# A change to a kernel

A Trainium2 kernel in Tile. Each change is traced through the code before it is run; then its result is given, and at the end why.

## The inputs

From the reference program:

~~~python
D_MODEL = 1024
BATCH = 1
SEQ = 1024
DEPTH = 1
DEC_BATCH = 1
DEC_SEQ = 32
PAST_LEN = 512
CHUNK = 64
H_A = 4
DK_A = 128
DV_A = 256
GATE_RANK = 16
GATE_TAU = 16.0
H_B = 8
HD_B = 64
BAND_CHUNKS = 8
REL_CLIP = 128
D_FF = 2816
CONV_W = 3
PLE_DIM = 256
EPS = 1e-6
QK_A = H_A * DK_A
V_A = H_A * DV_A
W_B = H_B * HD_B
REACH = BAND_CHUNKS * CHUNK
IN_SIZES = (QK_A, QK_A, V_A, V_A, GATE_RANK, W_B, W_B, W_B, D_MODEL, D_MODEL)
N_IN = sum(IN_SIZES)
kernel_name = 'hybrid_gla_chunkband_stream_step'
_drawn_inputs = setup_inputs
def setup_inputs(seed: int = 0) -> dict:
    key = jax.random.key(seed)
    ks = iter(jax.random.split(key, 32))
    nrm = lambda shape, scale: scale * jax.random.normal(next(ks), shape, jnp.float32)
    gain = lambda shape: 1.0 + nrm(shape, 0.01)
    lc = min(REACH, PAST_LEN)
    return {
        'x_prompt': nrm((BATCH, SEQ, D_MODEL), 1.0),
        'x_sample': nrm((DEC_BATCH, DEC_SEQ, D_MODEL), 1.0),
        'cache_attn_k': nrm((DEPTH, DEC_BATCH, lc, H_B, HD_B), 1.0),
        'cache_attn_v': nrm((DEPTH, DEC_BATCH, lc, H_B, HD_B), 1.0),
        'state_gla': nrm((DEPTH, DEC_BATCH, H_A, DK_A, DV_A), 1.0),
        'state_conv': nrm((DEPTH, DEC_BATCH, CONV_W - 1, D_FF), 1.0),
        'p_prompt': nrm((DEPTH, BATCH, SEQ, PLE_DIM), 1.0),
        'p_sample': nrm((DEPTH, DEC_BATCH, DEC_SEQ, PLE_DIM), 1.0),
        'g_pre_mix': gain((DEPTH, D_MODEL)),
        'w_in': nrm((DEPTH, D_MODEL, N_IN), D_MODEL ** -0.5),
        'w_a2': nrm((DEPTH, GATE_RANK, QK_A), GATE_RANK ** -0.5),
        'b_a2': nrm((DEPTH, QK_A), 0.1),
        'g_gla': gain((DEPTH, V_A)),
        'rel_bias': nrm((DEPTH, H_B, 2 * REL_CLIP + 1), 0.1),
        'w_br_a': nrm((DEPTH, V_A, D_MODEL), V_A ** -0.5),
        'w_br_b': nrm((DEPTH, W_B, D_MODEL), W_B ** -0.5),
        'w_out': nrm((DEPTH, D_MODEL, D_MODEL), D_MODEL ** -0.5),
        'g_post_mix': gain((DEPTH, D_MODEL)),
        'g_pre_ffn': gain((DEPTH, D_MODEL)),
        'w_up': nrm((DEPTH, D_MODEL, 2 * D_FF), D_MODEL ** -0.5),
        'conv_w': nrm((DEPTH, CONV_W, D_FF), CONV_W ** -0.5),
        'conv_b': nrm((DEPTH, D_FF), 0.02),
        'w_down': nrm((DEPTH, D_FF, D_MODEL), D_FF ** -0.5),
        'g_post_ffn': gain((DEPTH, D_MODEL)),
        'g_pre_ple': gain((DEPTH, D_MODEL)),
        'w_ple_gate': nrm((DEPTH, D_MODEL, D_MODEL), D_MODEL ** -0.5),
        'w_ple': nrm((DEPTH, PLE_DIM, D_MODEL), PLE_DIM ** -0.5),
        'g_post_ple': gain((DEPTH, D_MODEL)),
    }
def setup_inputs(seed=0):
    import zlib
    import numpy as np
    out = dict(_drawn_inputs(seed))
    spreads = {}
    factors = {'g_pre_mix': 3.649,
     'g_gla': 36.903,
     'rel_bias': 19.592,
     'g_post_mix': 35.787,
     'g_pre_ffn': 32.343,
     'conv_b': 21.021,
     'g_post_ffn': 196.482,
     'g_pre_ple': 193.336,
     'g_post_ple': 200.0,
     'cache_attn_k': 8.0,
     'cache_attn_v': 8.0,
     'state_conv': 4.205}
    for name, (base, spread) in spreads.items():
        noise = np.random.default_rng([zlib.crc32(name.encode()), seed]).standard_normal(out[name].shape)
        drawn = base * np.exp(spread * noise) if base else spread * noise
        out[name] = __import__('jax').numpy.asarray(drawn.astype(out[name].dtype))
    for name, factor in factors.items():
        out[name] = (out[name] * factor).astype(out[name].dtype)
    return out
~~~

## The kernel

This version passes the check below. Parts that the changes do not touch are left out, as marked.

~~~python
import contextlib
import itertools
import numpy as np
import concourse.bass as bass
import concourse.bacc as bacc
import concourse.tile as tile
from concourse import mybir
from concourse.bass_utils import run_bass_kernel_spmd
from concourse.masks import make_identity
F32 = mybir.dt.float32
F32R = mybir.dt.float32r
U8 = mybir.dt.uint8
AF = mybir.ActivationFunctionType
ALU = mybir.AluOpType
P = 128
D = 1024
KT = 8
NP = 1024
NS = 32
T = NP + NS
CHUNKS = ((0, 352), (352, 704), (704, 1056))
NC = len(CHUNKS)
# ... lines 23 to 45 left out
GA_DENSE = 4
# ... lines 47 to 87 left out
WS_ENG = (0, 0, 0, 0)
# ... lines 89 to 98 left out
def emit(tc, a):
    nc = tc.nc
    ve, ac, po, pe, dma = nc.vector, nc.scalar, nc.gpsimd, nc.tensor, nc.sync
# ... lines 102 to 106 left out
    def pool(name, bufs=1, side="left"):
        return tc.alloc_tile_pool(name=name, bufs=bufs, side=side, reuse_waits="tile")
    def tl(p, shape, dt=F32, tag=None, bufs=None):
        tag = tag or nm("t")
        kw = {} if bufs is None else {"bufs": bufs}
        return p.tile(list(shape), dt, name=nm(tag), tag=tag, **kw)
    psum = tc.alloc_tile_pool(name="psum", bufs=1, space=bass.MemoryType.PSUM, reuse_waits="tile")
    banks = [6, 2, 0]
    dram = tc.alloc_tile_pool(name="dram", bufs=1, space=bass.MemoryType.DRAM)
    def low(n):
        return tc.high_priority(offset=-n) if n else contextlib.nullcontext()
    def hp_if(f):
        return tc.high_priority() if f else contextlib.nullcontext()
    def repsum(spec):
        nonlocal psum
        psum.release()
        psum = tc.alloc_tile_pool(name=nm("psum"), bufs=1, space=bass.MemoryType.PSUM, reuse_waits="tile")
        banks[:] = spec
    def ps_mm():
        return tl(psum, [P, 512], tag="mm", bufs=banks[0])
    def ps_two():
        return tl(psum, [P, 2, 512], tag="two", bufs=banks[2])
    def ps_one():
        return tl(psum, [P, 512], tag="one", bufs=banks[1])
    cst = pool("cst")
    wp = pool("wp")
    ev = pool("ev0")
    evb = [4]
    def evt():
        return tl(ev, [P, T], tag="ev", bufs=evb[0])
# ... lines 137 to 148 left out
    def chunk(c):
        return slice(*CHUNKS[c])
# ... lines 151 to 159 left out
    def weights(src, eng=po, parts=1):
        raw = tl(wp, [P, KT, P], tag="raw", bufs=2)
        n = KT // parts
        for i in range(0, KT, n):
            dma.dma_start(raw[:, i : i + n], src[:, i : i + n])
        n = min(n, KT // 2)
        hi, lo = [], []
        with tc.high_priority():
            for i in range(0, KT, n):
                if i % (KT // 2) == 0:
                    hi.append(tl(wp, [P, KT // 2, P], F32R, tag="whi", bufs=4))
                    lo.append(tl(wp, [P, KT // 2, P], F32R, tag="wlo", bufs=4))
                b, d = slice(i, i + n), slice(i % 4, i % 4 + n)
                ac.activation(hi[-1][:, d], raw[:, b], AF.Copy)
                eng.tensor_tensor(lo[-1][:, d], raw[:, b], hi[-1][:, d], op=ALU.subtract)
        return hi, lo
# ... lines 176 to 186 left out
    def product(ps, hi, lo, blocks, xh, xl, first=True, last=True):
        n = len(blocks)
        for i, (b, kt) in enumerate(blocks):
            h, l = hi[b // 4][:, b % 4], lo[b // 4][:, b % 4]
            pe.matmul(ps, h, xh(kt), start=(first and i == 0), stop=False)
            pe.matmul(ps, h, xl(kt), start=False, stop=False)
            pe.matmul(ps, l, xh(kt), start=False, stop=(last and i == n - 1))
    def split_hi_lo(hi, lo, src):
        ac.activation(hi, src, AF.Copy)
        ve.tensor_tensor(lo, src, hi, op=ALU.subtract)
# ... lines 197 to 200 left out
        ps = ps_one()[:, :n]
# ... lines 202 to 215 left out
        ac.activation(y0, y0, AF.Exp, scale=-0.5)
        ve.tensor_tensor(t, y0, y0, op=ALU.mult)
        ve.scalar_tensor_tensor(t, t, -0.5, ps, op0=ALU.mult, op1=ALU.mult)
        ve.scalar_tensor_tensor(out, t, 1.5, y0, op0=ALU.add, op1=ALU.mult)
    def sum_squares(acc, i, src, eps_term, tmp, add=ve):
# ... lines 221 to 230 left out
    HT, HC = T // 2, T // 4
    one, two = slice(0, HT), slice(HT, T)
    HK = KT // 2
    up1, up2 = slice(0, HK), slice(HK, KT)
    def v2(t):
        return t.rearrange("p (j c) -> p j c", j=2)
    def ps_pair():
        return tl(psum, [P, 2, 512], tag="two", bufs=banks[2])
# ... lines 239 to 259 left out
    for kt in range(2):
        ac.dma_start(pin[:, kt, chunk(0)], a["p"][kt, :, chunk(0)])
    log_exp()
    def raw_load(src, parts=1):
        raw = tl(wp, [P, KT, P], tag="raw", bufs=2)
# ... lines 265 to 268 left out
    def raw_split(raw, p=wp, eng=ve, n=KT // 2, names=("whi", "wlo"), bufs=4):
        hi, lo = [], []
# ... lines 271 to 281 left out
        for kt in range(2):
# ... lines 283 to 288 left out
        for kt in range(2):
# ... lines 290 to 318 left out
        for j, ps in enumerate(ys[h.start][1]):
            ac.activation(y[:, j * HC : (j + 1) * HC], ps, AF.Ln)
        ac.activation(y, y, AF.Exp, scale=-0.5)
# ... lines 322 to 324 left out
        ve.tensor_tensor(t, y, y, op=ALU.mult)
        for j, ps in enumerate(parts):
            s = slice(j * HC, (j + 1) * HC)
            ve.scalar_tensor_tensor(t[:, s], t[:, s], -0.5, ps, op0=ALU.mult, op1=ALU.mult)
        ve.scalar_tensor_tensor(rs, t, 1.5, y, op0=ALU.add, op1=ALU.mult)
# ... lines 330 to 345 left out
        ve.tensor_tensor(l, raws[n], h, op=ALU.subtract)
# ... lines 347 to 365 left out
    S = {0: [lambda: p_split(1)], 2: [lambda: x_square(one, 0)], 3: [lambda: p_split(2), lambda: x_square(one, 1)],
# ... lines 367 to 374 left out
    for g, (n, c) in enumerate(PLE):
        s = chunk(c)
        hi, lo = wple[n // 4]
        ps = ps_mm()[:, : s.stop - s.start]
# ... lines 379 to 392 left out
    def plain_half(n, h, hook=lambda k: None):
        hi, lo = wfirst[n + 2]
# ... lines 395 to 402 left out
        for j, ps in enumerate(pss):
# ... lines 404 to 414 left out
        for j, ps in enumerate(pss):
# ... lines 416 to 494 left out
    d_ga = tl(dram, [8, P, T], tag="d_ga")
# ... lines 496 to 498 left out
    def in_strassen(n1, n2, f, d1, d2, gain=None):
        raw = early.pop("raw", None)
# ... lines 501 to 504 left out
        a11, a12, a21, a22 = raw[0][:, up1], raw[0][:, up2], raw[1][:, up1], raw[1][:, up2]
# ... lines 506 to 528 left out
        p1 = v2(tl(dq, [P, HT], tag="p1", bufs=1))
        q = v2(tl(dq, [P, HT], tag="c22", bufs=1))
        X = ps_pair()
# ... lines 532 to 538 left out
        s1 = plus(a21, a22, ALU.add)
        s2 = plus(s1, a11, ALU.subtract)
# ... lines 541 to 543 left out
        ve.tensor_tensor(c12, p1, Y_, op=ALU.add)
# ... lines 545 to 547 left out
        ve.tensor_tensor(q, p1, Z_, op=ALU.add)
# ... lines 549 to 551 left out
        s3 = plus(a11, a21, ALU.subtract)
        mul(Y, weight(s3), "t3", False, True)
        ve.tensor_tensor(c22, q, Y_, op=ALU.add)
        s4 = plus(a12, s2, ALU.subtract)
        mul(Z, weight(s4), "b22", False, True)
        ve.tensor_tensor(c12, c12, Z_, op=ALU.add)
# ... lines 558 to 562 left out
        ve.tensor_tensor(c21, p1, Y_, op=ALU.add)
# ... lines 564 to 581 left out
    def project(n, evac):
        hi, lo = weights(a["w_in"][n])
# ... lines 584 to 596 left out
    d_tb = tl(dram, [8, P, T], tag="d_tb")
# ... lines 598 to 603 left out
    B, HA, X, R, S = {}, {}, {}, {}, {}
# ... lines 605 to 652 left out
    tiles = gate_tiles[:1] + [t for hp in (1, 2, 3) for t in band_tiles(hp)] + head_tiles(0) + gate_tiles[1:2]
# ... lines 654 to 657 left out
    units = [(i, c) for i in range(FIRST) for c in range(NC)]
    units += [(FIRST + n, c) for n, c in ((0, 0), (1, 0), (0, 1), (1, 1), (0, 2), (1, 2))]
    fill = {"raw": {}, "w": {}, "at": 0, "load": 0, "split": 0, "now": None, "done": []}
    def load_tile():
        i = fill["load"]
        if i < len(tiles):
            fill["raw"][i] = tl(wp, [P, KT, P], tag="raw", bufs=2)
            dma.dma_start(fill["raw"][i], a["w_in" if i < FIRST else "w_br_b"][tiles[i][0]])
            fill["load"] += 1
    def split_tile():
        i = fill["split"]
        if i < fill["load"]:
            for half in range(2):
                split_half(half)
    def split_half(half):
        i = fill["split"]
        if i < fill["load"]:
            raw = fill["raw"][i][:, up2 if half else up1]
            h, l = [tl(wp, [P, HK, P], F32R, tag=t, bufs=4) for t in ("whi", "wlo")]
            split_hi_lo(h, l, raw)
# ... lines 678 to 682 left out
    def gate_rows(n2):
        for n in (2 * n2, 2 * n2 + 1):
            GB[n] = tl(bo, [P, T], tag=f"gb{n}") if n2 else evt()
            dma.dma_start(GB[n], d_gb[n])
    def times_gate(n, s, last):
        def evac(ps):
            ve.tensor_tensor(GB[n][:, s], ps, GB[n][:, s], op=ALU.mult)
            if last:
                dma.dma_start(d_tb[n], GB[n])
        return evac
    def unit_parts(i, c):
        hi, lo = fill["w"][i]
        s = chunk(c)
        if i < FIRST:
            jobs = [(KT, 0, xh, xl, lambda ps: tiles[i][1](ps, s))]
        else:
            jobs = [(KT // 2, n, OB["h"], OB["l"], times_gate(2 * tiles[i][0] + n, s, c == NC - 1)) for n in range(2)]
        at = 0
        for cnt, n, h, l, evac in jobs:
            ps = (ps_one if (i, c, n) == (FIRST + 1, NC - 1, 0) else ps_mm)()[:, : s.stop - s.start]
            for k in range(cnt):
                b = 4 * n + k
                wh, wl = hi[b // 4][:, b % 4], lo[b // 4][:, b % 4]
# ... lines 706 to 708 left out
                at += 1
                if k == cnt - 1:
                    fill["done"].append(lambda ps=ps, evac=evac: evac(ps))
                if at % 3 == 0:
                    yield
        yield
    def piece():
        if fill["now"] is None:
            if fill["at"] == len(units):
                return
            fill["now"] = unit_parts(*units[fill["at"]]), 0
        parts, n = fill["now"]
        next(parts)
        fill["now"] = (parts, n + 1) if n < 2 else None
        if n == 0:
            i, c = units[fill["at"]]
# ... lines 725 to 728 left out
        if n == 2:
            fill["at"] += 1
# ... lines 731 to 734 left out
    def band_constants():
        raw = tl(bp, [P, 640], tag="s", bufs=3)[:80, :512]
        mf = tl(bp, [P, 7, 64], tag="mf")
        po.memset(raw, 0.0)
# ... lines 739 to 743 left out
        for c in range(2):
            for l in range(7):
                yield
                m = 1 << l
                po.memset(mf[:, l], 1.0)
                v = mf[:, l].rearrange("p (n m) -> p n m", m=m)
                pat = [[-2 * m, 64 // m], [0, m]]
                po.affine_select(out=v, in_=v, pattern=pat, compare_op=ALU.is_ge, fill=0.0, base=(c - 1) * m, channel_multiplier=1)
                pat = [[2 * m, 64 // m], [0, m]]
                po.affine_select(out=v, in_=v, pattern=pat, compare_op=ALU.is_ge, fill=0.0, base=(2 - c) * m - 1, channel_multiplier=-1)
# ... lines 754 to 756 left out
    def band_loads(hp):
        d = B.setdefault(hp, {})
        d["kc"] = tl(bp, [P, 512], tag="kc")
        dma.dma_start(d["kc"], a["cache_k"][hp])
        d["cv"] = tl(bp, [P, 4, P], tag="cv")
        dma.dma_start(d["cv"], a["cache_v"][hp])
    def prepare(g):
        hp, hd = divmod(g, 2)
        d = B[hp]
        r = slice(64 * hd, 64 * hd + 64)
        o = slice(64 - 64 * hd, 128 - 64 * hd)
        if hd == 0:
            band_loads(hp)
        qs, kh, kl = [tl(bp, [P, w], F32R, tag=f"{x}{hd}") for x, w in (("qs", T), ("kh", T + 512), ("kl", T + 512))]
        vs = tl(bp, [P, 13, P], F32R, tag=f"vs{hd}")
        bias = tl(bp, [P, NS + 640], tag="bias", bufs=2)
        dma.dma_start(bias, a["rel"][2 * hp + hd])
        po.memset(bias[64:128, NS : NS + 64], NEG)
        po.memset(bias[0:64, NS + 576 : NS + 640], NEG)
        d[hd] = qs, kh, kl, vs, bias
        parts = [(slice(0, HT), d["k"][:, one]), (slice(HT, T), d["k"][:, two]), (slice(T, T + 512), d["kc"])]
# ... lines 778 to 793 left out
        ve.tensor_tensor(qs[o, one], d["q"][r, one], qs[r, one], op=ALU.subtract)
        dma.dma_start(kl[o].bitcast(F32), kl[r].bitcast(F32))
        yield
        ps = ps_one()
        for j in range(8):
            pe.transpose(ps[:, 64 * j : 64 * j + 64], d["v"][r, j * P : (j + 1) * P], ident[r, r])
        src = ps.rearrange("p (j f) -> p j f", f=64)
        ac.activation(vs[:, 0:8, r], src, AF.Copy)
        ve.tensor_tensor(qs[o, two], d["q"][r, two], qs[r, two], op=ALU.subtract)
        ve.tensor_tensor(vs[:, 0:8, o], src, vs[:, 0:8, r], op=ALU.subtract)
        yield
        ps = ps_one()
# ... lines 806 to 812 left out
    def band_head(hp, hd):
        r = slice(64 * hd, 64 * hd + 64)
        o = slice(64 - 64 * hd, 128 - 64 * hd)
        d = B.setdefault(hp, {})
        d["exp"] = []
        def probs(q0, nq, k0, w, b0):
            qs, kh, kl, vs, bias = d[hd]
# ... lines 820 to 823 left out
            for i in range(h):
                ks = slice(k0 + i * wh, k0 + (i + 1) * wh)
# ... lines 826 to 832 left out
            d["exp"].append(lambda: ac.activation(s, s, AF.Exp, scale=-1.0, bias=sm[:nq], accum_out=d["sums"][hd][:nq, q0 // P : q0 // P + 1]))
            return s
        def transposed(parts, nq, out):
# ... lines 836 to 838 left out
            tv = tp[: parts[0][2], : len(parts) * nq].rearrange("p (b q) -> p b q", q=nq)
            ac.activation(out[0], tv, AF.Copy)
            ve.tensor_tensor(out[1], tv, out[0], op=ALU.subtract)
# ... lines 842 to 845 left out
        def pair(t):
# ... lines 847 to 849 left out
            at = {(k, j): 2 * i + j for i, k in enumerate(both) for j in range(2)}
            at[use[1][-1], 1] = 9 if full else 2 * len(both) + 1
            if full:
                at[use[0][0], 0] = 8
            got = {}
            def first(j):
                w = len(use[j]) * P
                got[j] = probs((2 * t + j) * P, P, use[j][0] * P, w, 640 - w)
            def second(j):
                if j == 0:
                    for x in "hl":
                        got[x] = tl(bp, [P, 10, P], F32R, tag="pt", bufs=3)
                ks = both if full or j == 0 else list(use[1])
                a0 = at[ks[0], j]
                transposed([(got[j], (k - use[j][0]) * P, P) for k in ks], P, [got[x][:, a0 : a0 + 2 * len(ks) - 1 : 2] for x in "hl"])
                if j == 1 and full:
                    transposed([(got[0], 0, P), (got[1], 4 * P, P)], P, [got[x][:, 8:10] for x in "hl"])
            def third():
                vs = d[hd][3]
                ps = ps_one()
                work = [(k, 0, 2) for k in both] + [(k, j, j + 1) for j in range(2) for k in use[j] if k not in both]
                for i, (k, j0, j1) in enumerate(work):
                    a0 = at[k, j0]
                    for x in "hl":
                        pe.matmul(ps[:, j0 * P : j1 * P], vs[:, k], got[x][:, a0 : a0 + j1 - j0],
                                  start=(i == 0 and x == "h"), stop=(i == len(work) - 1 and x == "l"))
                gather(ps, 256, d["ob"][r, 256 * t : 256 * t + 256])
            return [(lambda: first(0), lambda: second(0), None), (lambda: first(1), lambda: second(1), third)]
        def sample():
            got = {}
            def first():
                got["s"] = probs(NP, NS, NP, 512 + NS, -NS)
            def second():
                p = got["p"] = tl(bp, [P, 10, P], F32R, tag="pt", bufs=3)
                transposed([(got["s"], NS + b * P, P) for b in range(4)], NS, [p[:, :4, x : x + NS] for x in (0, NS)])
                transposed([(got["s"], 0, NS)], NS, [p[:NS, 4:5, x : x + NS] for x in (0, NS)])
            def third():
                vs = d[hd][3]
                ps = ps_one()
                for k in range(5):
                    n = P if k < 4 else NS
                    pe.matmul(ps[:, : 2 * NS], vs[:n, 8 + k], got["p"][:n, k, : 2 * NS], start=(k == 0), stop=(k == 4))
                t = tl(bp, [P, 256], tag="ot", bufs=2)[r, : 2 * NS]
                ac.activation(t, ps[o, : 2 * NS], AF.Copy)
                ve.tensor_tensor(t, ps[r, : 2 * NS], t, op=ALU.add)
# ... lines 895 to 900 stand in the diff
        for t in d["sums"]:
            po.memset(t, 1.0)
    def band_end(hp):
        d = B[hp]
        for hd in range(2):
            ve.reciprocal(d["sums"][hd], d["sums"][hd])
        dma.dma_start(d_ob[hp], d["ob"])
        yield
        ps = ps_one()
        for hd in range(2):
            pe.transpose(ps[:9, hd * P : hd * P + P], d["sums"][hd], ident)
        inv = tl(bp, [P, 256], tag="ot", bufs=2)[:9]
        ac.activation(inv, ps[:9, : 2 * P], AF.Copy)
        dma.dma_start(d_inv[hp].rearrange("h (n q) -> n h q", q=P), inv.rearrange("n (h q) -> n h q", q=P))
        yield
    def decays(h):
        g = HA[h]
        b = ub = tl(gp, [P, T], tag="b", bufs=1) if h else evt()
        alr = (tl(ev, [P, T], F32R, tag="ev", bufs=evb[0]) if h else tl(bp, [P, T], F32R, tag="qs0"))[:80]
        ua = evt() if h else tl(bp, [P, T + 512], tag="kh0")[:, :T]
        po.dma_start(alr, d_alr)
        yield
        for c in range(NC):
            s = chunk(c)
# ... lines 925 to 929 left out
        ac.activation(ua, ua, AF.Exp, scale=-1.0)
        yield
        ac.activation(ua, ua, AF.Ln, bias=1.0)
        yield
        for n in range(9):
            s = slice(n * P, min(T, n * P + P))
# ... lines 936 to 957 left out
        bo, ps = blocks(both[:, 1], 1), g["ps"]
# ... lines 959 to 972 left out
    B[0] = {x: evt() for x in "kqv"}
    for i, x in enumerate("qkv"):
        dma.dma_start(B[0][x], d_b0[i])
    for x in "kv":
        dma.dma_start(a[f"o_{x}p"][0], B[0][x][:, 512:NP])
        dma.dma_start(a[f"o_{x}s"][0], B[0][x][:, NP:])
# ... lines 979 to 985 left out
    for i in range(18):
        if i >= 8:
            next(steps, None)
        flush()
        piece()
    WORK = [w for hp in range(4) for hd in range(2) for w in band_head(hp, hd)]
    NW = len(WORK) // 8
    end, made = iter(()), band_constants()
    for i in range(len(WORK) + SK + 1):
        g, j = divmod(i, NW)
        hp, hd = divmod(g, 2)
        if g < 8:
            if j == 0:
                if hd == 0:
                    band_sums(hp)
                steps = prepare(g + 1) if g < 7 else decays(0)
            if j == 3 and hd == 0:
                B[hp]["ob"] = evt()
            WORK[i][0]()
            B[hp]["exp"].pop()()
# ... lines 1006 to 1011 stand in the diff
            WORK[n][2]()
        if SK <= i < len(WORK) + SK:
            WORK[i - SK][1]()
        flush()
        if i % 2 or g == 8:
            piece()
        next(end, None)
        if n >= 0 and n % (2 * NW) == 2 * NW - 1:
            end = band_end(n // (2 * NW))
            next(end)
    flush()
    while fill["now"]:
        piece()
        flush()
    next(end)
    bp.release()
    repsum((2, 6, 0))
    d_oa = tl(dram, [8, P, T], tag="d_oa")
    gp = pool("gp")
    SEGS = [(0, 256), (256, 256), (512, 256), (768, 288)]
# ... lines 1032 to 1034 left out
    for t in scores:
        po.memset(t, 0.0)
    po.memset(scores_s, 0.0)
# ... lines 1038 to 1044 left out
        ps = ps_one()
# ... lines 1046 to 1050 left out
    def seg(u):
        h, s = divmod(u, 4)
# ... lines 1053 to 1056 left out
    def differences(u, ls):
        g, h, s, t0, nt = seg(u)
        b = g["b"]
        if ls[0] == 1:
            X[u] = tl(gp, [P, 8, 288], tag="x", bufs=2)
        x = X[u]
        for l in ls:
            m, w = 1 << l, level_width(l, nt)
            bv = b[:, 0, t0 : t0 + w]
            at, ref = [bass.AP(bv.tensor, bv.offset + o, [bv.ap[0], [2 * m, w // (2 * m)], [T + e, 2], [d, m]]) for o, e, d in ((0, m, 1), (m - 1, 0, 0))]
            ve.tensor_tensor(x[:, l - 1, :w].rearrange("p (n h m) -> p n h m", h=2, m=m), at, ref, op=ALU.subtract)
    def exponentials(u, ls):
        g, h, s, t0, nt = seg(u)
        x = X[u]
        for l in ls:
# ... lines 1072 to 1077 left out
            if l == 6:
                for o in range(0, 256, 64):
                    later, n = o // 64 % 2, (t0 + o) // P
                    d = (o + P) % 256 if later else o
                    ac.activation(x[:, 5, d : d + 64], g["b"][:, 0, t0 + o : t0 + o + 64], AF.Exp, scale=(-1.0 if later else 1.0) / TAU,
                                  bias=g["refs"][:, 9 + 8 * later + n : 10 + 8 * later + n])
# ... lines 1084 to 1088 left out
    def factors(u, ls):
        g, h, s, t0, nt = seg(u)
        x = X[u]
# ... lines 1092 to 1096 left out
                    ve.tensor_tensor(x[:, 6:8, 256:nt], x[:, 6:8, 256:nt], g["ps"][:, : 2 * NS].rearrange("p (a j) -> p a j", a=2), op=ALU.mult)
# ... lines 1098 to 1106 left out
    def level_bank(u, l):
        return R[u]["lo" if l < 4 else "hi"][:, 128 * (l % 4) : 128 * (l % 4) + 128]
    def level_start(u):
        g, h, s, t0, nt = seg(u)
        r = R.setdefault(u, {})
        r.update({"dg": ps_one(), "lo": ps_one(), "hi": ps_one()})
# ... lines 1113 to 1122 left out
    def level_products(u, between):
        g, h, s, t0, nt = seg(u)
        x = X[u]
# ... lines 1126 to 1146 left out
        ps = ps_one()[:, :P]
# ... lines 1148 to 1150 left out
    def key_turns(u):
# ... lines 1152 to 1154 left out
        for n, o, w in r["ns"]:
            pe.transpose(kp[:w, o : o + P], X[u][:, 6, o : o + w], ident)
    def key_copies(u):
        r = R[u]
        kt = r["kt"] = tl(gp, [P, 2, P], tag="kt", bufs=1)
        ac.activation(kt, r["kp"][:, :256].rearrange("p (c t) -> p c t", t=P), AF.Copy)
# ... lines 1161 to 1184 left out
    def updates(u):
# ... lines 1186 to 1188 left out
        for i in range(2):
            pe.matmul(up[:, 256 * i : 256 * i + 256], r["kt"][:, i], g["vt"][:, r["ns"][i][0]], start=True, stop=True)
# ... lines 1191 to 1203 left out
    def outputs(u):
        g, h, s, t0, nt = seg(u)
        r, x = R[u], X[u]
        ps = r["o"] = ps_one()
# ... lines 1208 to 1220 left out
    def rows(h, t0, nt):
        return slice(2 * h, 2 * h + 2), slice(None), slice(t0, t0 + nt)
# ... lines 1223 to 1236 left out
    def squares_a(u):
        r = R[u]
        parts = parts_of(u)
        v = r["sums"] = tl(gp, [P, 3], tag="sums", bufs=2)
        t = r["t"] = tl(gp, [P, 3, 256], tag="ot", bufs=1)
        if len(parts) > 2:
            po.memset(v, 1.0)
        for w, i, ps in parts:
# ... lines 1245 to 1247 left out
    def roots(u):
# ... lines 1249 to 1251 left out
        ac.activation(y, r["sums"][:, :n], AF.Ln)
        ac.activation(y, y, AF.Exp, scale=-0.5)
        v, rs = r["sums"][:, :n], tl(gp, [P, 3], tag="rs", bufs=2)[:, :n]
        ve.scalar_tensor_tensor(v, y, -0.5, v, op0=ALU.mult, op1=ALU.mult)
        ve.tensor_tensor(v, v, y, op=ALU.mult)
        ve.scalar_tensor_tensor(rs, v, 1.5, y, op0=ALU.add, op1=ALU.mult)
# ... lines 1258 to 1260 left out
        for w, i, ps in parts_of(u):
# ... lines 1262 to 1264 left out
        ps = r["ot"] = ps_one()
# ... lines 1266 to 1272 left out
    def results(u):
        g, h, s, t0, nt = seg(u)
        r = R.pop(u)
        X.pop(u)
# ... lines 1277 to 1280 left out
        dma.dma_start(d_oa[rows(h, t0, nt)].rearrange("j p t -> p j t"), o[:, :, :nt])
    HD = FT // 2
    d_ws = tl(dram, [4, 4, P, HD * P], tag="d_ws")
# ... lines 1284 to 1286 left out
    def weight_sum(i, m, at):
        x, y = WSUMS[i]
        po.dma_start(d_ws[i, m, 0:1, 0:1], at)
        po.dma_start(d_ws[i, m], x[m])
        po.dma_start(d_ws[i, m], y[m], accum_op=ALU.add)
# ... lines 1292 to 1298 left out
    next(chain)
    next(chain)
# ... lines 1301 to 1307 left out
    for f in chain:
        pass
# ... lines 1310 to 1315 left out
    while fill["at"] < 3 * 15 + 1:
        piece()
        flush()
    def branch_rows():
        both = tl(gp, [P, 5 * T // 2], tag="kq", bufs=2)[:, : 2 * T].rearrange("p (i t) -> p i t", i=2)
        OB["t"] = [both[:, 0], both[:, 1], evt(), evt()]
        r = tl(gp, [P, 9, 256], tag="vt", bufs=2).rearrange("p n v -> p (n v)")
        for k, t in enumerate(OB["t"]):
            dma.dma_start(t, d_ob[k])
            rb = r[:, k % 2 * T : k % 2 * T + T]
            for hd in range(2):
                dma.dma_start(rb[64 * hd : 64 * hd + 64], d_inv[k, hd, :T].partition_broadcast(64))
            yield
            ve.tensor_tensor(t, t, rb, op=ALU.mult)
    def branch_split(c):
        for k, t in enumerate(OB["t"]):
            h, l, t = OB["h"][:, k, chunk(c)], OB["l"][:, k, chunk(c)], t[:, chunk(c)]
# ... lines 1333 to 1337 left out
    need = [fill["at"] + n / 30 for n in range(82, 82 * 12 + 1, 82)]
    need += [3 * FIRST - (3 * FIRST - need[-1]) * n / 3 for n in (2, 1)]
    level_start(0)
    for u in range(16):
        h, s = divmod(u, 4)
        if s == 0:
            if h == 3:
                rows_times = branch_rows()
                next(rows_times, None)
# ... lines 1347 to 1351 left out
        weight_sum(h, s, X[u][0:1, 0, 0:1])
# ... lines 1353 to 1355 left out
        if s == 3:
            next(chain, None)
        def states():
# ... lines 1359 to 1363 left out
            if s == 3:
                next(chain, None)
# ... lines 1366 to 1392 left out
        if s == 3:
            next(chain, None)
# ... lines 1395 to 1409 left out
        if u >= 12:
            next(rows_times, None)
        flush()
        n = (5, 4, 2, 0)[s]
        steps_of(lambda: next(chain, None), n - n // 2)
# ... lines 1415 to 1417 left out
        steps_of(lambda: next(chain, None), n // 2)
        piece()
        if u == 14:
            while fill["at"] < 3 * FIRST:
                piece()
                flush()
            xp.release()
            key_copies(15)
            bo = pool("bo", side="right")
            for x in "hl":
                OB[x] = tl(bo, [P, 4, T], F32R, tag="b" + x)
            branch_split(0)
            split_tile()
            load_tile()
            gate_rows(1)
        roots(u)
        if u < 14 and fill["at"] + (fill["now"] or (0, 0))[1] / 3 < need[u]:
            piece()
        if u == 13:
            next(rows_times, None)
            gate_rows(0)
    flush()
    piece()
    flush()
    piece()
    flush()
    output_copies(15)
    output_turns(15)
    results(15)
    while fill["at"] < len(units):
        if fill["at"] == len(units) - 1 and fill["now"] is None:
            split_tile()
# ... lines 1450 to 1467 stand in the diff
            n = 2 * n2 + i
            g = evt()
# ... lines 1470 to 1503 stand in the diff
    zp = pool("zp", side="right")
    wo = pool("wo", side="right")
    def split_into(p, src, n, eng=ve):
        raw = tl(wp, [P, KT, P], tag="raw", bufs=2)
        dma.dma_start(raw, src)
        hi, lo = [], []
        for b in (slice(0, KT // 2), slice(KT // 2, KT)):
            hi.append(tl(p, [P, KT // 2, P], F32R, tag="ahi", bufs=n))
            lo.append(tl(p, [P, KT // 2, P], F32R, tag="alo", bufs=n))
            ac.activation(hi[-1], raw[:, b], AF.Copy)
            eng.tensor_tensor(lo[-1], raw[:, b], hi[-1], op=ALU.subtract)
        return hi, lo
    def pairs(t):
        return [t[:, k : k + 2] for k in range(0, KT, 2)]
    def newton(out, ps, tmp):
        y, t = [tl(tmp, [P, CW], tag=n, bufs=1) for n in ("y0", "y1")]
        ac.activation(y, ps, AF.Ln)
        ac.activation(y, y, AF.Exp, scale=-0.5)
        ve.tensor_tensor(t, y, y, op=ALU.mult)
        ve.scalar_tensor_tensor(t, t, -0.5, ps, op0=ALU.mult, op1=ALU.mult)
        ve.scalar_tensor_tensor(out, t, 1.5, y, op0=ALU.add, op1=ALU.mult)
    def squares(tmp, acc, i, src, later=False):
        if i == 0:
            ac.activation(acc, src, AF.Square)
            return None
        sq = tl(tmp, [P, 2, CW], tag="sq", bufs=2 if tmp is zp else 1)
        ac.activation(sq, src, AF.Square)
# ... lines 1531 to 1535 left out
        if later:
# ... lines 1537 to 1541 left out
    def norm_steps(tmp, c, z, acc, g, resid, keep, g_next, dst, spill=None, used=(CW,) * 4):
        s = chunk(c)
# ... lines 1544 to 1558 left out
        nres = 4 if tmp is zp else 2
        def load(i):
            res.append(tl(tmp, [P, 2, CW], tag="res", bufs=nres))
            dma.dma_start(res[i], both(resid, i))
        def times(i, g, r):
            if g is None:
# ... lines 1565 to 1568 left out
        for i in range(nres):
            load(i)
# ... lines 1571 to 1576 left out
        for i in range(KT // 2):
# ... lines 1578 to 1581 left out
            if len(res) < KT // 2:
                load(len(res))
            po.dma_start(both(keep, i), zs[i])
# ... lines 1585 to 1597 left out
        for i in range(KT // 2):
            times(i, g_next, rstd(s))
            if spill is not None:
                po.dma_start(both(spill, i), zs[i])
# ... lines 1602 to 1613 left out
    def norm_part(count):
        for i in range(count):
            next(norm, None)
    def out_weights(n):
        if n < KT:
            wout[n] = weights(a["w_out"][n], ve) if n < 2 else split_into(wo, a["w_out"][n], 12)
    upraw, wup = {}, {}
    def up_load(i):
        if i < len(AHEAD):
            if i % 5 < 2:
                upraw[i] = tl(wp, [P, KT, P], tag="raw", bufs=2)
# ... lines 1625 to 1627 left out
    def up_split(i, p):
        if i < len(AHEAD):
            h, l = [tl(wp, [P, HK, P], F32R, tag=t, bufs=4) for t in ("whi", "wlo")]
            split_hi_lo(h, l, upraw[i][:, p * HK : p * HK + HK])
# ... lines 1632 to 1634 left out
    for c in range(NC):
        s = chunk(c)
        z = tl(zp, [P, KT, CW], tag="z", bufs=2)
        acc = tl(zp, [P, 2, CW], tag="accz", bufs=1)
        for n in range(KT):
            hi, lo = wout[n]
            ps = ps_mm()
            product(ps[:, :CW], hi, lo, [(k, k) for k in range(KT)], lambda k: mh[:, k, s], lambda k: ml[:, k, s])
# ... lines 1643 to 1646 left out
            if c == NC - 1 and n in (3, 4):
                up_load(n - 3)
            if c == NC - 1 and n in (4, 5):
# ... lines 1650 to 1662 left out
        norm = norm_steps(zp, c, z, acc, None, a["x"], d_x1, G_PRE_FFN,
                          lambda i, s=s: [t[:, 2 * i : 2 * i + 2, s] for t in (hh, hl)], d_hn,
                          (min(CW, max(0, HT - s.start)),) * 2 + (CW,) * 2)
        if c < NC - 1:
            next(norm)
            for i in rest or ():
                pass
        else:
            norm = itertools.chain(rest, norm)
    wo.release()
    d_b = tl(dram, [7, HD, P, T // 2], tag="d_b")
    fp = pool("fp")
    GW = 2 + NP + 2 + NS
    def up_buffers(f):
        gx = tl(fp, [P, GW], tag="gx", bufs=3)
        av = tl(fp, [P, T], tag="av", bufs=3)
        po.memset(gx[:, 0:2], 0.0)
        po.tensor_copy(gx[:, NP + 2 : NP + 4], convst[:, f])
        return gx, av
    def activate(f, gx, av):
        for i in activate_steps(f, gx, av):
            pass
    def activate_steps(f, gx, av):
# ... lines 1686 to 1692 left out
        po.tensor_copy(convo[:, f, 0:2], gx[:, NP : NP + 2])
        po.tensor_copy(convo[:, f, 2:4], gx[:, GW - 2 : GW])
# ... lines 1695 to 1698 left out
        for o, g, neg in ((slice(0, HT), slice(0, HT), not top), (slice(HT, NP), slice(HT, NP), top), (slice(NP, T), slice(NP + 2, None), top)):
# ... lines 1700 to 1704 left out
        def to(x, q, **kw):
            o = d_b[q, k].rearrange("q p t -> p q t")
            po.dma_start(o, x if len(x.shape) == 3 else x.unsqueeze(1).to_broadcast([P, o.shape[1], HT]), **kw)
        both, sm = av.rearrange("p (q t) -> p q t", q=2), gc[:, :HT] if f == FT - 1 else tl(sw, [P, HT], tag="sm", bufs=1)
        ve.tensor_tensor(sm, av[:, one], av[:, two], op=ALU.add)
        if top:
            to(both, slice(0, 5, 4))
            to(sm, slice(1, 4))
        else:
            to(both, slice(5, 7))
            to(av[:, two], slice(2, 5, 2), accum_op=ALU.add)
            to(sm, slice(3, 4), accum_op=ALU.add)
    d_e = tl(dram, [len(AHEAD), P, T], tag="d_e")
    XS = {}
    def quarter_sums():
        XS["b11"] = [t[:, up1, one] for t in (hh, hl)]
        XS["b21"] = [t[:, up2, one] for t in (hh, hl)]
        XS["b22"] = [t[:, up2, two] for t in (hh, hl)]
        XS["t4"] = [t[:, up1, two] for t in (hh, hl)]
        XS["t3"] = [tl(sr, [P, HK, HT], F32R, tag="t3" + x) for x in "hl"]
        for n in ("t1", "t2"):
            XS[n] = [tl(sp, [P, HK, HT], F32R, tag=n + x, bufs=1) for x in "hl"]
        of = (("t4", HK, one), ("t1", 0, one), ("t3", 0, two), ("t2", HK, two))
        for n, r, h in of:
            for k in range(HK):
# ... lines 1730 to 1740 left out
        for k in range(HK):
            b11, b22, b12, b21 = [XS[f"t{n}"][1].bitcast(F32)[:, k] for n in range(1, 5)]
            t = dict(zip(("t1", "t3", "t2"), p1_tiles(2) + [tl(sw, [P, HT], tag="c22", bufs=1)]), t4=tl(sw, [P, HT], tag="ws", bufs=3))
            for n, x, y in (("t1", b12, b11), ("t3", b22, b12)):
# ... lines 1745 to 1757 left out
    def ahead_product(X, i, p, js=(0, 1)):
        h, l = wup[i, p]
        xh_, xl_ = [t[:, p * HK : p * HK + HK] for t in (hh, hl)]
# ... lines 1761 to 1766 left out
    def ahead_out(X, av, p, js=(0, 1)):
# ... lines 1768 to 1772 left out
    def up_ahead():
        X, av, done, at = {}, {}, [], [0]
# ... lines 1775 to 1777 left out
        def step(i, p, js, after=()):
# ... lines 1779 to 1819 left out
    def up_strassen(f):
        raw = [tl(wp, [P, KT, P], tag="raw", bufs=2), sw_raw()[:, : KT * P].rearrange("p (k c) -> p k c", c=P)]
        for r, n in zip(raw, (f, FT + f)):
            dma.dma_start(r, a["w_up"][n])
        a11, a12, a21, a22 = raw[0][:, up1], raw[0][:, up2], raw[1][:, up1], raw[1][:, up2]
# ... lines 1825 to 1847 left out
        p1 = v2(p1_tiles(1)[0])
# ... lines 1849 to 1857 left out
        if not ahead:
            X = ps_pair()
# ... lines 1860 to 1862 left out
        s1 = plus(a21, a22, ALU.add, WS_ENG[0])
        s2 = plus(s1, a11, ALU.subtract, WS_ENG[1])
        if f == FT - 1:
# ... lines 1866 to 1871 left out
            s3 = plus(a11, a21, ALU.subtract, WS_ENG[2])
# ... lines 1873 to 1875 left out
            V, U = ps_pair(), ps_pair()
            V_, U_ = V[:, :, :HC], U[:, :, :HC]
            W = ps_pair()
# ... lines 1879 to 1896 left out
        ve.tensor_tensor(c12, p1, Y_, op=ALU.add)
# ... lines 1898 to 1902 left out
        ve.tensor_tensor(q, p1, Z_, op=ALU.add)
# ... lines 1904 to 1906 left out
        s3 = plus(a11, a21, ALU.subtract, WS_ENG[2])
# ... lines 1908 to 1911 left out
        ve.tensor_tensor(c12, c12, Z_, op=ALU.add)
        mul(Y, weight(a22, WL_ENG[6]), "t4", False, True)
        ve.tensor_tensor(c21, p1, Y_, op=ALU.add)
# ... lines 1915 to 1925 left out
    sx = pool("sx")
# ... lines 1927 to 1933 left out
    WSRC = (quarter_of(0, 0), d_ws[1], d_ws[2], quarter_of(1, 1), quarter_of(0, 1), d_ws[0], d_ws[3])
# ... lines 1935 to 1957 left out
    def row_split(p, i):
# ... lines 1959 to 1961 left out
        at = (6 * p + i) % 9
# ... lines 1963 to 1965 left out
    def gate_ahead(n):
        raw = []
        def load():
# ... lines 1969 to 1977 left out
    def w_load(u):
        if u < NU:
            src = WSRC[u // 4][u % 4].rearrange("p (k c) -> p k c", c=P)
# ... lines 1981 to 2000 left out
    X = {}
    z = None
    def down_out(p, m):
        ps = X[m][:, :, :HC]
# ... lines 2005 to 2013 left out
    def square_sum(acc, i, src, later=False):
# ... lines 2015 to 2033 left out
        ve.tensor_tensor(l, acc, h, op=ALU.subtract)
        return h, l
    def spare_sums(ms, h, l):
        W = 132
# ... lines 2038 to 2052 left out
    def inverse(out, parts, load=True):
# ... lines 2054 to 2059 left out
        for ps, s in parts:
            ac.activation(like(y, ps, s), ps, AF.Ln)
        ac.activation(y, y, AF.Exp, scale=-0.5)
# ... lines 2063 to 2072 left out
    def norm_rows(s, rs, acc):
        zs, res = pairs_of(s), []
        def load(i):
# ... lines 2076 to 2125 left out
    def norm_second():
# ... lines 2127 to 2137 left out
        def tail(j, hl):
            parts = own_sums(*hl)
            r2, vs = tl(np_, [P, HC], tag="r2", bufs=1), []
# ... lines 2141 to 2143 left out
        hl = yield from head(0)
# ... lines 2145 to 2150 left out
        hl = yield from more
# ... lines 2152 to 2179 left out
    def gate_weights(n):
        src = d_gate[n].rearrange("p (x k c) -> p x k c", x=2, c=P)
# ... lines 2182 to 2210 left out
    for u in range(NU):
# ... lines 2212 to 2214 left out
        for q in range(3):
            h, l = wsp.pop((u, q))
            for k in range(KS[q], KS[q + 1]):
                wh, wl = h[:, k - KS[q]], l[:, k - KS[q]]
                xh_, xl_ = [t[:, k % 2] for t in rows[p, k // 2]]
# ... lines 2220 to 2301 left out
    ag, sums = {}, {}
    def last_total(c):
        sums[c] = total(ag[c])
    def last_sum(c):
        sums[c] = own_sums(*sums[c])
# ... lines 2307 to 2310 left out
        sums[c] = rs
# ... lines 2312 to 2328 left out
        ve.tensor_tensor(zz, t, g, op=ALU.mult)
# ... lines 2330 to 2336 left out
        ve.tensor_tensor(zz, t, g, op=ALU.mult)
# ... lines 2338 to 2368 left out
    after, vs = None, []
    tg = {}
    parts = [(0, n, j) for n in range(KT) for j in range(2)] + [(c, n, 0) for c in (1, 2) for n in range(KT)]
    for at, (c, n, j) in enumerate(parts):
# ... lines 2373 to 2391 left out
        ps = ps_mm()[:, :HC]
# ... lines 2393 to 2395 left out
        later = after() if after else None
        after = None
# ... lines 2398 to 2421 left out
        if c or j:
            if c < 2:
                after = lambda x=(c, n, tg[c], sg): gated_row(*x)
            else:
                after = lambda x=(n, tg[c], sg): gated(*x)
    log_exp()
    ps = ps_one()[:, :HC]
# ... lines 2429 to 2436 left out
    sums[2] = rs
# ... lines 2438 to 2457 left out
def kernel(**inputs):
# ... lines 2459 to 2471 left out
    arr["w_br_a"] = _slabs(i["w_br_a"][0], tiles8)
# ... lines 2473 to 2486 left out
    at = np.concatenate([np.arange(512, 512 + NS), np.arange(640)])
    at = np.clip(512 + np.arange(P)[:, None] - at[None, :], -128, 128) + 128
# ... lines 2489 to 2516 left out
~~~

## The check

Each version is built for the chip and then run in the instruction-level simulator with its race detector on. The run must end, and the outputs must be finite and agree with the reference within bounds. A version can fail by a data race, a semaphore race, a deadlock, NaN or inf, wrong values, a read of memory that it has not written, or a refusal by the build. The simulator fills memory that was never written with NaN and refuses most reads of bytes that still belong to an earlier tile. Tile gives a tile its slot at its first write; tiles of one tag take their slots in the order in which the code first writes them, while other ready work may be reordered; a deadlock over slots is found when the kernel is built.

## Change 1, to the kernel above

~~~diff
--- before.py
+++ after.py
@@ -895,6 +895,16 @@
                 ve.tensor_tensor(d["ob"][r, NP:], t[:, :NS], t[:, NS:], op=ALU.add)
             return [(first, second, third)]
         return [w for t in range(4) for w in pair(t)] + sample()
+    d_wa = tl(dram, [HK, P, 4, HK * P], tag="d_wa")
+    def branch_quarter(i, j, m):
+        return a["w_br_a"][4 * i + m, :, HK * j : HK * j + HK].rearrange("p k c -> p (k c)")
+    def branch_sum(n, at):
+        i, m = divmod(n, HK)
+        x, y = (((1, 0), (1, 1)), (0, (0, 0)), (1, (0, 1)), ((0, 0), (1, 0)))[i]
+        o = d_wa[m, :, i]
+        po.dma_start(o[0:1, 0:1], at)
+        po.dma_start(o, d_wa[m, :, x] if isinstance(x, int) else branch_quarter(*x, m))
+        po.dma_start(o, branch_quarter(*y, m), accum_op=ALU.add)
     def band_sums(hp):
         d = B[hp]
         d["sums"] = [tl(bp, [P, 9], tag="sums", bufs=4) for hd in range(2)]
@@ -1006,6 +1016,10 @@
             next(steps, None)
             if j % 3 == 2:
                 next(made, None)
+            if j % 4 == 3 and g:
+                n = 2 * (g - 1) + j // 4
+                if n < 4 * HK:
+                    branch_sum(n, B[hp]["sums"][hd][0:1, 0:1])
         piece()
         n = i - SK - 1
         if n >= 0 and WORK[n][2]:
@@ -1450,18 +1464,22 @@
         piece()
         flush()
     order.__exit__(None, None, None)
-    repsum((3, 1, 2))
+    repsum((0, 0, 4))
     gp.release()
     gc.release()
     op = pool("op")
     oa = [[tl(op, [P, T], F32R, tag=f"oa{kt}{x}") for x in "hl"] for kt in range(KT)]
-    def rows_split(kts):
-        for kt in kts:
-            t = evt()
-            for c in ((None,) if kt < 6 else range(NC)):
-                s = slice(0, T) if c is None else chunk(c)
-                dma.dma_start(t[:, s], d_oa[kt, :, s])
-                split_hi_lo(oa[kt][0][:, s], oa[kt][1][:, s], t[:, s])
+    tq = pool("tq")
+    XO = {n: [[tl(tq, [P, HT], F32R, tag=f"{n}{k}{x}") for x in "hl"] for k in range(HK)] for n in ("t1", "t2")}
+    XO |= {n: [[t[:, h] for t in oa[r + k]] for k in range(HK)] for n, r, h in (("b11", 0, one), ("b21", HK, one), ("b22", HK, two), ("t4", 0, two))}
+    sx = pool("sx")
+    def raw_row(k):
+        return oa[k][1].bitcast(F32)
+    for k in range(HK):
+        for r in (k, HK + k):
+            dma.dma_start(raw_row(r), d_oa[r])
+    def split_both(n, k, t):
+        split_hi_lo(*XO[n][k], t)
     def branch_b(n2):
         hi, lo = fill["w"].pop(FIRST + 2) if n2 == 2 else weights(a["w_br_b"][n2])
         for i in range(2):
@@ -1470,34 +1488,158 @@
             dma.dma_start(g, d_gb[n])
             for c in range(NC):
                 s = chunk(c)
-                ps = ps_mm()[:, : s.stop - s.start]
+                ps = ps_pair()[:, 0, : s.stop - s.start]
                 product(ps, hi, lo, [(4 * i + k, k) for k in range(4)], lambda k: OB["h"][:, k, s], lambda k: OB["l"][:, k, s])
                 ve.tensor_tensor(g[:, s], ps, g[:, s], op=ALU.mult)
             dma.dma_start(d_tb[n], g)
+    sums = {}
+    def first_sums(k):
+        r = raw_row(k)
+        sums[k] = tl(sx, [P, HT], tag="n", bufs=4)
+        ve.tensor_tensor(sums[k], r[:, one], r[:, two], op=ALU.subtract)
+        split_both("t1", k, sums[k])
+        split_both("b11", k, r[:, one])
+    def second_sums(k):
+        ve.scalar_tensor_tensor(sums[k], sums[k], -1.0, raw_row(HK + k)[:, two], op0=ALU.mult, op1=ALU.subtract)
+        split_both("t2", k, sums[k])
+    def third_sums(k):
+        r1, r2 = raw_row(k), raw_row(HK + k)
+        t3 = tl(sx, [P, HT], tag="t", bufs=1)
+        ve.tensor_tensor(t3, r2[:, two], r1[:, two], op=ALU.subtract)
+        split_both("t3", k, t3)
+        ve.scalar_tensor_tensor(sums[k], sums[k], -1.0, r2[:, one], op0=ALU.mult, op1=ALU.subtract)
+        split_hi_lo(*oa[HK + k], r2)
+        split_both("t4", k, sums[k])
     branch_b(2)
-    rows_split(range(0, 3))
+    for k in range(HK):
+        first_sums(k)
     branch_b(3)
-    rows_split(range(3, 8))
     bo.release()
+    tr = pool("tr", side="right")
+    XO["t3"] = [[tl(tr, [P, HT], F32R, tag=f"t3{k}{x}") for x in "hl"] for k in range(HK)]
+    for k in range(HK):
+        second_sums(k)
+    for k in range(HK):
+        third_sums(k)
+    BK = [ps_pair() for i in range(4)]
+    mh = ml = mp = None
+    def branch_weights(m):
+        raw = tl(wp, [P, KT, P], tag="raw", bufs=2)
+        dma.dma_start(raw, a["w_br_a"][m])
+        yield from (raw[:, up1], raw[:, up2])
+    def branch_half(t):
+        h, l = [tl(wp, [P, HK, P], F32R, tag=x, bufs=4) for x in ("whi", "wlo")]
+        with tc.high_priority():
+            split_hi_lo(h, l, t)
+        return h, l
+    def branch_raws(m):
+        w = {}
+        for names, src in ((("a11", "a12"), a["w_br_a"][m]), (("s0", "s1"), d_wa[m, :, 0:2]), (("s3", "s2"), d_wa[m, :, 2:4]), (("a22",), a["w_br_a"][HK + m, :, up2])):
+            raw = tl(wp, [P, KT, P], tag="raw", bufs=2)
+            n = len(names)
+            dma.dma_start(raw[:, : HK * n].rearrange("p (i k) c -> p i (k c)", i=n) if n > 1 and names[0] != "a11" else raw[:, : HK * n], src)
+            for i in range(n):
+                w[names[i]] = raw[:, HK * i : HK * i + HK]
+                yield w
+    def branch_product(X, w, n, first, last):
+        h, l = branch_half(w)
+        for j in range(2):
+            s = slice(j * HC, (j + 1) * HC)
+            for k in range(HK):
+                xh_, xl_ = [t[:, s] for t in XO[n][k]]
+                o = X[:, j, :HC]
+                pe.matmul(o, h[:, k], xh_, start=(first and k == 0), stop=False, skip_group_check=True)
+                pe.matmul(o, h[:, k], xl_, start=False, stop=False, skip_group_check=True)
+                pe.matmul(o, l[:, k], xh_, start=False, stop=(last and k == HK - 1), skip_group_check=True)
+    def half_tile():
+        return tl(sx, [P, HT], tag="n", bufs=4)
+    class Pair:
+        pass
+    def pair_start(m):
+        q = Pair()
+        q.m, q.x, q.v, q.w = m, BK[3 * (m % 2)], BK[1], BK[2]
+        q.raw = {}
+        q.load = branch_raws(m)
+        q.g = [evt() for i in range(2)]
+        for i in range(2):
+            dma.dma_start(q.g[i], d_ga[m + HK * i])
+            if m + HK * i >= GA_DENSE:
+                ac.activation(q.g[i], q.g[i], AF.Sigmoid)
+        branch_product(q.x, pair_raw(q, "a11"), "b11", True, False)
+        q.p1 = half_tile()
+        ac.activation(v2(q.p1), q.x[:, :, :HC], AF.Copy)
+        return q
+    def pair_raw(q, n):
+        while n not in q.raw:
+            q.raw = next(q.load)
+        return q.raw[n]
+    def gated_part(q, i, h, x, sign):
+        o = v2(q.g[i][:, h])
+        if sign < 0:
+            ve.scalar_tensor_tensor(o, x, -1.0, o, op0=ALU.mult, op1=ALU.mult)
+        else:
+            ve.tensor_tensor(o, x, o, op=ALU.mult)
+    def pair_rest(q, after):
+        X, V, W = [t[:, :, :HC] for t in (q.x, q.v, q.w)]
+        branch_product(q.v, pair_raw(q, "s0"), "t1", True, False)
+        v0 = half_tile()
+        ac.activation(v2(v0), V, AF.Copy)
+        branch_product(q.x, pair_raw(q, "s1"), "t2", False, False)
+        s1 = half_tile()
+        ac.activation(v2(s1), X, AF.Copy)
+        branch_product(q.v, pair_raw(q, "s3"), "b22", False, True)
+        ve.tensor_tensor(v2(s1), V, v2(s1), op=ALU.add)
+        gated_part(q, 0, two, v2(s1), 1)
+        branch_product(q.x, pair_raw(q, "s2"), "t3", False, False)
+        ve.tensor_tensor(v2(v0), X, v2(v0), op=ALU.add)
+        gated_part(q, 1, two, v2(v0), -1)
+        branch_product(q.w, pair_raw(q, "a12"), "b21", True, True)
+        ve.tensor_tensor(v2(q.p1), W, v2(q.p1), op=ALU.add)
+        gated_part(q, 0, one, v2(q.p1), 1)
+        later = after()
+        branch_product(q.x, pair_raw(q, "a22"), "t4", False, True)
+        gated_part(q, 1, one, X, -1)
+        return later
+    def add_rows(q):
+        for i in range(2):
+            po.dma_start(d_tb[q.m + HK * i], q.g[i], accum_op=ALU.add)
+    q = pair_start(0)
+    for m in range(HK):
+        after = (lambda: pair_start(m + 1)) if m + 1 < HK else (lambda: None)
+        if m + 1 == HK:
+            tv = [evt() for i in range(2)]
+            for i in range(2):
+                dma.dma_start(tv[i], d_tb[m + HK * i])
+        following = pair_rest(q, after)
+        if m + 1 < HK:
+            add_rows(q)
+            q = following
+    tr.release()
+    sx.release()
+    tq.release()
     mp = pool("mp", side="right")
     mh = tl(mp, [P, KT, T], F32R, tag="mh")
     ml = tl(mp, [P, KT, T], F32R, tag="ml")
-    for n in range(KT):
-        hi, lo = weights(a["w_br_a"][n])
-        g, t = evt(), evt()
-        dma.dma_start(g, d_ga[n])
-        dma.dma_start(t, d_tb[n])
-        if n >= GA_DENSE:
-            ac.activation(g, g, AF.Sigmoid)
-        for c in range(NC):
-            s = chunk(c)
-            ps = ps_mm()[:, : s.stop - s.start]
-            product(ps, hi, lo, [(k, k) for k in range(KT)], lambda k: oa[k][0][:, s], lambda k: oa[k][1][:, s])
-            ve.tensor_tensor(g[:, s], ps, g[:, s], op=ALU.mult)
-            ve.tensor_tensor(g[:, s], g[:, s], t[:, s], op=ALU.add)
-            split_hi_lo(mh[:, n, s], ml[:, n, s], g[:, s])
+    def mix_load(c):
+        s = chunk(c)
+        for k in (0, 1, 2, 4, 5, 6):
+            dma.dma_start(ml[:, k, s].bitcast(F32), d_tb[k, :, s])
+    def mix_split(k, c):
+        s = chunk(c)
+        split_hi_lo(mh[:, k, s], ml[:, k, s], ml[:, k, s].bitcast(F32))
+    def mix_last(c):
+        s = chunk(c)
+        for i in range(2):
+            ve.tensor_tensor(q.g[i][:, s], q.g[i][:, s], tv[i][:, s], op=ALU.add)
+            split_hi_lo(mh[:, q.m + HK * i, s], ml[:, q.m + HK * i, s], q.g[i][:, s])
+    for c in range(NC):
+        mix_load(c)
+        for k in (0, 1, 2, 4, 5, 6):
+            mix_split(k, c)
+        mix_last(c)
     op.release()
     ev.release()
+    repsum((3, 1, 2))
     d_x1 = tl(dram, [8, P, T], tag="d_x1")
     d_hn = tl(dram, [8, P, T], tag="d_hn")
     hh, hl = mh, ml
~~~

### Trace

1. Hunks in order.
 - New DRAM tile `d_wa` [4, 128, 4, 512], with helpers `branch_quarter` and `branch_sum`, which issue gpsimd DMAs.
 - Calls to `branch_sum` inside the band loop.
 - `repsum((0, 0, 4))`: four two-bank PSUM tiles. New pools `tq`, `sx`, `tr`; tiles `oa` and `XO`.
 - `branch_b` moves from `ps_mm` to `ps_pair`.
 - `first_sums`, `second_sums`, `third_sums` replace `rows_split`.
 - The dense branch product becomes seven half products per pair m = 0..3, with `BK`, `raw`, `whi`/`wlo`, and tags `n` and `ev`.
 - `d_tb` receives accumulating DMAs, and `mh`/`ml` are filled by `mix_load`, `mix_split`, `mix_last`.
 - `repsum((3, 1, 2))` moves to the end.

2. Meaning of the four stored sums. In `branch_sum`, `i, m = divmod(n, 4)`.
 - Slot 0 is a21+a22.
 - Slot 1 is slot 0 plus a11.
 - Slot 2 is slot 1 plus a12.
 - Slot 3 is a11+a21.
 In `branch_raws`, `("s3", "s2")` takes `d_wa[m, :, 2:4]`, so "s3" is the sum of all four quarters and "s2" is a11+a21. The names look swapped; step 3 decides.

3. Do the signs fit?
 - `first_sums` gives t1 = b11−b12.
 - `second_sums` gives t2 = b12−b11−b22.
 - `third_sums` gives t3 = b22−b12 and t4 = b22−b12+b11−b21.
 X after a11·b11 and s1·t2, plus V after s0·t1 and all·b22, must equal a12·b22 + a11·b12.
 - Coefficients of a11: b11 + (b12−b11−b22) + b22 = b12.
 - Coefficient of a12: b22.
 - Coefficients of a21 and a22: (b12−b11−b22)+(b11−b12)+b22 = 0.
 That is C12. X plus (a11+a21)·t3 plus v0:
 - a11: b11+b12−b11−b22+b22−b12 = 0.
 - a21: (b12−b11−b22)+(b22−b12)+(b11−b12) = −b12.
 - a22: −b11+b12−b22+b11−b12 = −b22.
 This is −C22, gated with sign −1. The last X adds a22·t4 and has a21: −b11, a22: −b21, which is −C21, also sign −1. p1+W is C11. The algebra holds, and the names are only labels.

4. Which n does the band loop produce? Per head, `pair(t)` returns two items for four t and `sample()` one, so 9 items. `WORK` has 72 and NW = 9, with j running 0..8. `if j % 4 == 3 and g:` is true at j = 3 and j = 7, where j // 4 is 0 and 1. The lines are indented like `next(steps, None)`, within `if g < 8:`, so g is 1..7.
 - g = 1: n = 0, 1.
 - g = 4: n = 6, 7.
 - g = 7: n = 12, 13.
 The guard `n < 4 * HK` (16) never cuts anything. For i from 72 on, g is 8 and the block is skipped.

5. So what happens to n = 14 and 15? They are i = 3 with m = 2 and m = 3: `d_wa[2, :, 3]` and `d_wa[3, :, 3]`. `branch_sum` is a new name and the diff has only this call. `d_wa` is also new, so no left-out older line can write it. Neither slot gets even the marker write `o[0:1, 0:1]`.

6. Are they read? `pair_rest` calls `pair_raw(q, "s3")`, and the generator then loads `d_wa[m, :, 2:4]`, both slots in one DMA. For m = 0 and 1 all bytes are there (n = 8, 12 and 9, 13). For m = 2 the second half of that DMA reads 128 × 512 words that were never written. Then `branch_product(q.x, pair_raw(q, "s2"), "t3", ...)` multiplies them into X, and thence v0, `q.g[1]` and `d_tb[6]`. m = 3 repeats it. This holds on every schedule.

7. Ordering of the sums that do exist. n = 4..7 read slot 0, written at n = 0..3; n = 8..11 read slot 1. These DRAM tile accesses are tracked, and the accumulate follows the copy into the same bytes by a tracked dependency. The marker reads `B[hp]["sums"][hd][0:1, 0:1]`, which `band_sums` memset to 1.0 first.

8. In-place splits. `raw_row(k)` is the bytes of `oa[k][1]`; the hi copy reads them before the subtraction overwrites the same addresses. `third_sums` takes t3 and t4 from `r1[:, two]` and `r2` before the t4 split and `split_hi_lo(*oa[HK + k], r2)` overwrite them. Nothing is lost.

9. PSUM. Four tiles of 4 KiB are all eight banks. Pair m uses `BK[3 * (m % 2)]`, `BK[1]`, `BK[2]`. Each j half lies in its own bank, 264 fp32 wide, and only the opening product of a group starts with k == 0, so as the Trainium skill says of `first_mm`, no other open group's bits are cleared. A synchronised read in mid group is allowed there too.

10. Slots of `raw`, two buffers. The first tile holds a11 and a12, and a12 is consumed after s2, while the third tile is wanted before that. The second tile is free after s1, so the third can take its slot if any free slot serves. The next pair's a11 tile is first written before the current a22 tile, by when the a12 and s2 tiles have been split. No cycle follows. For `n`, the current three plus the next p1 make four. For `ev`, two gates per pair, two pairs, then `tv` with the last pair make four, if `evb` is still 4; lines that might alter it are left out.

11. Space at the peak with `bo` live: op 67584, tq 33792, sx 10560, ev 16896 if `evb` is still 4, wp 24576, bo about 42240, in all 195648 B. Against about 208 KiB, about 17,200 B would then remain for constants whose lines are left out, so the total cannot be closed. Release order `tr`, `sx`, `tq`, `op`, `ev` keeps each side's stack order.

12. The end. `q` stays the m = 3 pair; `tv` holds `d_tb[3]` and `d_tb[7]`; `mix_load` takes the other six rows after their accumulates. No stale row is found.

13. Weighing. The certain fault is that only 14 of 16 sums are made, and pairs m = 2 and 3 load slot 3 of `d_wa` unwritten. The read itself comes first; NaN in the outputs would be its consequence, so E is the near alternative. Slot order in `raw` and the unprinted space total are lesser build risks. The forecast is a failure by reading memory never written.

Verdict before the run: it reads memory that it has not written, or goes out of bounds (chance of passing: 3 in 100).

### Result

The version produced NaN or inf.

~~~text
NonfiniteError: d_wa_411_3253 has 65536 nan elements, 50%
~~~

## Trying a fix

Steps 4 to 6 found it: n = 14 and 15 are never issued. The 65536 NaNs are slot 3, 128 × 512 words, 50% of the load `d_wa[m, :, 2:4]`. The repair must issue all sixteen sums; three per head does so under the existing guard.

~~~diff
--- before.py
+++ after.py
@@ -1017,6 +1017,6 @@
             if j % 3 == 2:
                 next(made, None)
-            if j % 4 == 3 and g:
-                n = 2 * (g - 1) + j // 4
+            if j % 3 == 2 and g:
+                n = 3 * (g - 1) + j // 3
                 if n < 4 * HK:
                     branch_sum(n, B[hp]["sums"][hd][0:1, 0:1])
~~~

With j = 2, 5, 8, heads g = 1 to 6 give n = 0 to 17, and `n < 4 * HK` keeps exactly 0 to 15, in an order that makes slots 0 and 1 before their readers. The markers still read memset `sums`, before `band_end`. No tile or pool grows. The build already got through, and the algebra of step 3 holds, so what remains is a hidden fault in the final rows or rounding near a bound. Chance of passing: 88 in 100.

The patched version passed the check.

The run confirms that all sixteen slices are written before their loads and that the values agree; the patched version was not run on a chip. The patch cures the fault and gives up no part of the change. The simulator also settled the hidden-fault and rounding risks of the forecast.

## Why change 1 failed

Each slice that a consumer loads must first be written by some producer. `branch_raws` takes slots 2 and 3 of `d_wa` in one load for every m, whatever `branch_sum` has made. Before the change, the dense loop read its weights straight from the input `a["w_br_a"]`, so no count of calls mattered.

The fault would be there on a chip too (not run): the code feeds whatever DRAM holds there into the product with "t3".

The trace in hindsight. The cause was right and step 5 decides it, with step 4's count and step 6's reader.
Step 13 is wrong in its forecast of the class of failure: the run ended as NaN or inf, reported on `d_wa` itself. Its clause that NaN in the outputs would be the consequence was not tested, since the message names no output.
Step 6's "m = 3 repeats it" is false for the last stop: `add_rows` is skipped there and `q.g[1]` goes to `mix_last`, not `d_tb`.
Steps 10 and 11 rested on left-out lines; the build settles slots and space.

To carry over. When work that fills a scratch tensor is spread over the trips of another loop, count the indices that its guard and offset really produce and compare them with every slice that the consumer loads; a bound such as `n < 4 * HK` shows only that the count does not go over.
